# A change to a kernel

A Trainium2 kernel in raw Bass. Each change is traced through the code before it is run; then its result is given, and at the end why.

## The inputs

From the reference program:

~~~python
D_MODEL = 1024
BATCH = 1
SEQ = 1024
DEPTH = 1
GRID_W = 64
CTX_LEN = 256
D_SSD = D_MODEL
SSD_HEADDIM = 64
SSD_HEADS = D_SSD // SSD_HEADDIM
SSD_GROUPS = 4
SSD_HEADS_PER_GROUP = SSD_HEADS // SSD_GROUPS
SSD_STATE = 128
CONV_W = 5
CHUNK = 128
CONV_DIM = D_SSD + 2 * SSD_GROUPS * SSD_STATE
D_FOURIER = D_MODEL // 2
FOURIER_GROUPS = 4
FOURIER_CH = D_FOURIER // FOURIER_GROUPS
D_MIX = D_SSD + D_FOURIER
D_PROJ = D_SSD + CONV_DIM + 2 * SSD_HEADS + D_FOURIER
N_EXPERT_GROUPS = 4
EXPERTS_PER_GROUP = 8
N_EXPERTS = N_EXPERT_GROUPS * EXPERTS_PER_GROUP
TOP_K_INNER = 2
D_EXPERT = D_MODEL // 2
EXPERT_BLOCK = 128
EPS = 1e-6
SSM_WIDTH = D_MODEL // 2
SSM_GROUP_CH = 16
SSM_GROUPS = SSM_WIDTH // SSM_GROUP_CH
SSM_STATE = 64
SGU_WIDTH = D_MODEL // 2
SGU_HEADS = 8
SGU_HEAD_DIM = SGU_WIDTH // SGU_HEADS
SGU_CHUNK = 128
IN_WIDTH = SSM_WIDTH + 2 * SGU_WIDTH
N_GROUPS = 4
N_EXPERTS_2 = N_GROUPS * EXPERTS_PER_GROUP
TOP_K = 2
D_FF_EXPERT = D_MODEL // 2
def setup_inputs(seed=0):
    out = dict(first_inputs(seed))
    for name, value in second_inputs(seed + 1).items():
        if name != "x":
            out[name + "_2"] = value
    return out
def setup_inputs(seed=0):
    import zlib
    import numpy as np
    out = dict(_drawn_inputs(seed))
    spreads = {}
    factors = {}
    for name, (base, spread) in spreads.items():
        noise = np.random.default_rng([zlib.crc32(name.encode()), seed]).standard_normal(out[name].shape)
        drawn = base * np.exp(spread * noise) if base else spread * noise
        out[name] = jnp.asarray(drawn.astype(out[name].dtype))
    for name, factor in factors.items():
        out[name] = (out[name] * factor).astype(out[name].dtype)
    return out
~~~

## The kernel

This version passes the check below. Parts that the changes do not touch are left out, as marked.

~~~python
import math
from contextlib import ExitStack
import concourse.bass as bass
from concourse import mybir
P = 128
D = 1024
SEQ = 1024
T = SEQ // P
J = D // P
N_EXPERTS = 32
# ... lines 11 to 16 stand in the diff
TINY = 1e-37
POOL_DMA_SEMAPHORES = 9
# ... lines 19 to 25 left out
AX = mybir.AxisListType
def bc(ap, n, axis):
    wide = ap.unsqueeze(axis)
    shape = list(wide.shape)
    shape[axis] = n
    return wide.broadcast_to(shape)
def moe_phase(nc, tag, x_in, mod, norm_w, w_rg, b_rg, w_re, b_re, w_gate, w_up, w_down, yrows, pool_dma, keep):
# ... lines 33 to 36 left out
    NE, NG = w_gate.shape[0], w_re.shape[0]
    EG = NE // NG
    NF = w_gate.shape[2]
# ... lines 40 to 45 stand in the diff
        def sem(name):
            return ctx.enter_context(nc.semaphore(f"{tag}_{name}"))
        def kept(name, shape, dt=F32):
            return keep.enter_context(nc.sbuf_tensor(f"{tag}_{name}", shape, dt))
        X, ident = kept("X", [P, T, D]), kept("ident", [P, P])
        gate1, gate2, ss, rstd = (kept(n, [P, T]) for n in ("gate1", "gate2", "ss", "rstd"))
        pos1, pos2 = kept("pos1", [P, T], I32), kept("pos2", [P, T], I32)
        NB = NPAIR + 2
        NHI = NB * PAIR // SB
        WF = J // 2 * NF
        idx_a, idx_b = (sb(n, [P, NB], I32) for n in ("idxa", "idxb"))
        idx_w, first = sb("idxw", [P, NB], I32), sb("first", [P, 1], I32)
# ... lines 58 to 67 left out
        with ExitStack() as c2:
            def sb2(name, shape, dt=F32):
                return c2.enter_context(nc.sbuf_tensor(f"{tag}_{name}", shape, dt))
# ... lines 71 to 86 left out
            iota_p = sb2("iota_p", [P, 1])
            tokf = sb2("tokf", [P, T])
            iota_s = sb2("iota_s", [P, NHI])
# ... lines 90 to 111 left out
            nbig, nsml = sb2("nbig", [P, NE]), sb2("nsml", [P, NE])
            thr = sb2("thr", [P, NE])
            onese = sb2("onese", [P, NE])
            bend, send = sb2("bend", [P, NE]), sb2("send", [P, NE])
            bst, sst = sb2("bst", [P, NE]), sb2("sst", [P, NE])
            sbase, bbase = sb2("sbase", [P, NE]), sb2("bbase", [P, NE])
            half, npair, over, gain = (sb2(n, [P, 1]) for n in ("half", "npair", "over", "gain"))
# ... lines 119 to 122 left out
            early = sb2("early", [P, NE])
# ... lines 124 to 130 stand in the diff
            ps_l = ps2("ps_l", [P, T, 64])
            ps_q = ps2("ps_q", [P, 2, 512])
            ps_r, ps_c = (ps_q[:, 0, h * T * NE:(h + 1) * T * NE].rearrange("p (t e) -> p t e", e=NE) for h in range(2))
            ps_f = ps_q[:, 1, 0:2 * NB].rearrange("p (c i) -> p c i", c=2)
            ps_e = ps_q[:, 0, 0:NB]
# ... lines 136 to 159 left out
            with nc.Block() as block:
                @block.sync
                def _(sp):
# ... lines 163 to 179 left out
                    for r in range(RXS):
# ... lines 181 to 186 stand in the diff
                                   allow_small_or_imprecise_dtypes=True).then_inc(s_const, 1)
                    nc.gpsimd.iota(tokf[:, :], [[P, T]], base=-PAD, channel_multiplier=1,
                                   allow_small_or_imprecise_dtypes=True).then_inc(s_const, 1)
                    nc.gpsimd.iota(iota_s[:, :], [[1, NHI]], base=0, channel_multiplier=0,
# ... lines 191 to 302 left out
                def _(v):
                    n = [0]
                    def link(ins):
                        n[0] += 1
                        ins.then_inc(s_d, 1)
                        v.wait_ge(s_d, n[0])
# ... lines 309 to 377 left out
                    link(nc.vector.scalar_tensor_tensor(out=nbig[:, :], in0=cnt[:, :], scalar=SB + 0.5, in1=nbig[:, :],
                                                        op0=ALU.is_gt, op1=ALU.mult))
                    link(nc.vector.tensor_scalar(nbig[:, 0:1], nbig[:, 0:1], 1.0, None, ALU.max))
                    link(nc.vector.tensor_scalar(thr[:, :], nbig[:, :], float(P), None, ALU.mult))
                    link(nc.vector.tensor_tensor(nsml[:, :], cnt[:, :], thr[:, :], ALU.is_gt))
                    link(nc.vector.memset(nsml[:, 1:2], 1.0))
                    for n_, end, st in ((nbig, bend, bst), (nsml, send, sst)):
                        link(nc.vector.tensor_tensor_scan(end[:, :], onese[:, :], n_[:, :], 0.0, ALU.mult, ALU.add))
                        link(nc.vector.tensor_tensor(st[:, :], end[:, :], n_[:, :], ALU.subtract))
                    n_big, n_sml = bend[:, NE - 1:NE], send[:, NE - 1:NE]
                    v.sem_inc(s_step, 1)
                    link(nc.vector.tensor_tensor(half[:, :], n_big, n_sml, ALU.add))
                    link(nc.vector.tensor_scalar(half[:, :], half[:, :], 0.5, 0.25, ALU.mult, ALU.add))
# ... lines 391 to 397 stand in the diff
                    link(nc.vector.tensor_scalar(sbase[:, :], sbase[:, :], gain[:, 0:1], over[:, 0:1], ALU.mult, ALU.add))
                    link(nc.vector.scalar_tensor_tensor(out=sbase[:, :], in0=sst[:, :], scalar=float(PAIR), in1=sbase[:, :],
                                                        op0=ALU.mult, op1=ALU.add))
                    link(nc.vector.tensor_tensor(sbase[:, :], sbase[:, :], thr[:, :], ALU.subtract))
                    link(nc.vector.tensor_scalar(bbase[:, :], bst[:, :], float(PAIR), None, ALU.mult))
# ... lines 403 to 407 left out
                    link(nc.vector.scalar_tensor_tensor(out=place[:, :, :], in0=place[:, :, :], scalar=float(PAIR - P),
# ... lines 409 to 414 left out
                    for Mk, pos in ((M1, pos1), (M2, pos2)):
                        link(nc.vector.tensor_tensor(pr[:, :, :], Mk[:, :, :], slot[:, :, :], ALU.mult))
                        link(nc.vector.tensor_reduce(posf[:, :], pr[:, :, :], AX.X, ALU.add))
# ... lines 418 to 422 left out
                        link(nc.vector.scalar_tensor_tensor(out=pl[:, :], in0=ph[:, :], scalar=-float(SB), in1=posf[:, :],
                                                            op0=ALU.mult, op1=ALU.add))
                        link(nc.vector.tensor_tensor(ol[:, k, :, :], bc(iota_s[:, 0:SB], T, 1), bc(pl[:, :], SB, 2), ALU.is_equal))
# ... lines 426 to 432 stand in the diff
                    link(nc.vector.tensor_scalar(upper[:, :], iota_p[:, :], SB - 0.5, 2.0 * PAD, ALU.is_gt, ALU.add))
                    v.wait_ge(s_ft, 1)
# ... lines 435 to 458 stand in the diff
    return X, ident, gate1, gate2, ss, rstd, pos1, pos2, s_ga
def mixed_moe(nc, tag, mix, mod, norm_w, w_rg, b_rg, w_re, b_re, w_gate, w_up, w_down, final_w, x_out, yrows, pool_dma):
# ... lines 461 to 464 left out
    NE, NG = w_gate.shape[0], w_re.shape[0]
    EG = NE // NG
    NF = w_gate.shape[2]
# ... lines 468 to 473 stand in the diff
        def sem(name):
            return ctx.enter_context(nc.semaphore(f"{tag}_{name}"))
        X = sb("X", [P, T, D])
        ident = sb("ident", [P, P])
        NB = NPAIR + 2
        NHI = NB * PAIR // SB
        gate1, gate2, ss, rstd = (sb(n, [P, T]) for n in ("gate1", "gate2", "ss", "rstd"))
        pos1, pos2 = sb("pos1", [P, T], I32), sb("pos2", [P, T], I32)
        idx_a, idx_b = (sb(n, [P, NB], I32) for n in ("idxa", "idxb"))
        idx_w, first = sb("idxw", [P, NB], I32), sb("first", [P, 1], I32)
# ... lines 484 to 498 left out
        with ExitStack() as c2:
            size = [4 * (D + D // 2 + 12 * WF)]
            def sb2(name, shape, dt=F32):
                size[0] += 4 * math.prod(shape[1:])
                return c2.enter_context(nc.sbuf_tensor(f"{tag}_{name}", shape, dt))
# ... lines 504 to 510 left out
            nbig, nsml, thr, bend, send, bst, sst, sbase, bbase, early = (
                sb2(n, [P, NE]) for n in ("nbig", "nsml", "thr", "bend", "send", "bst", "sst", "sbase", "bbase", "early"))
# ... lines 513 to 519 stand in the diff
            xs = sb2("xs", [P, RXS, D])
            xT = sb2("xT", [P, J, P])
# ... lines 522 to 527 left out
            iota_e, iota_p = sb2("iota_e", [P, NE]), sb2("iota_p", [P, 1])
            tokf, iota_s = sb2("tokf", [P, T]), sb2("iota_s", [P, NHI])
# ... lines 530 to 551 left out
            with nc.Block() as block:
                @block.sync
                def _(sp):
# ... lines 555 to 575 left out
                        sp.dma_start(w_b[p][:, :], piece_b(1, p)).then_inc(s_wb[p], 16)
                    for r in range(RXS):
# ... lines 578 to 583 stand in the diff
                                   allow_small_or_imprecise_dtypes=True).then_inc(s_const, 1)
                    nc.gpsimd.iota(tokf[:, :], [[P, T]], base=-PAD, channel_multiplier=1,
                                   allow_small_or_imprecise_dtypes=True).then_inc(s_const, 1)
                    nc.gpsimd.iota(iota_s[:, :], [[1, NHI]], base=0, channel_multiplier=0,
# ... lines 588 to 702 left out
                def _(v):
                    n = [0]
                    def link(ins):
                        n[0] += 1
                        ins.then_inc(s_d, 1)
                        v.wait_ge(s_d, n[0])
# ... lines 709 to 776 left out
                    link(nc.vector.scalar_tensor_tensor(out=nbig[:, :], in0=ps_n, scalar=SB + 0.5, in1=nbig[:, :],
                                                        op0=ALU.is_gt, op1=ALU.mult))
                    link(nc.vector.tensor_scalar(nbig[:, 0:1], nbig[:, 0:1], 1.0, None, ALU.max))
                    link(nc.vector.tensor_scalar(thr[:, :], nbig[:, :], float(P), None, ALU.mult))
                    link(nc.vector.tensor_tensor(nsml[:, :], ps_n, thr[:, :], ALU.is_gt))
                    link(nc.vector.memset(nsml[:, 1:2], 1.0))
                    for n_, end, st in ((nbig, bend, bst), (nsml, send, sst)):
                        link(nc.vector.tensor_tensor_scan(end[:, :], onese[:, :], n_[:, :], 0.0, ALU.mult, ALU.add))
                        link(nc.vector.tensor_tensor(st[:, :], end[:, :], n_[:, :], ALU.subtract))
                    n_big, n_sml = bend[:, NE - 1:NE], send[:, NE - 1:NE]
                    v.sem_inc(s_step, 1)
                    link(nc.vector.tensor_tensor(half[:, :], n_big, n_sml, ALU.add))
                    link(nc.vector.tensor_scalar(half[:, :], half[:, :], 0.5, 0.25, ALU.mult, ALU.add))
# ... lines 790 to 796 stand in the diff
                    link(nc.vector.tensor_scalar(sbase[:, :], sbase[:, :], gain[:, 0:1], over[:, 0:1], ALU.mult, ALU.add))
                    link(nc.vector.scalar_tensor_tensor(out=sbase[:, :], in0=sst[:, :], scalar=float(PAIR), in1=sbase[:, :],
                                                        op0=ALU.mult, op1=ALU.add))
                    link(nc.vector.tensor_tensor(sbase[:, :], sbase[:, :], thr[:, :], ALU.subtract))
                    link(nc.vector.tensor_scalar(bbase[:, :], bst[:, :], float(PAIR), None, ALU.mult))
# ... lines 802 to 806 left out
                    link(nc.vector.scalar_tensor_tensor(out=place[:, :, :], in0=place[:, :, :], scalar=float(PAIR - P),
# ... lines 808 to 813 left out
                    for Mk, pos in ((M1, pos1), (M2, pos2)):
# ... lines 815 to 821 left out
                        link(nc.vector.scalar_tensor_tensor(out=pl[:, :], in0=ph[:, :], scalar=-float(SB), in1=posf[:, :],
                                                            op0=ALU.mult, op1=ALU.add))
                        link(nc.vector.tensor_tensor(ol[:, k, :, :], bc(iota_s[:, 0:SB], T, 1), bc(pl[:, :], SB, 2), ALU.is_equal))
                        nc.vector.tensor_tensor(oh[:, k, :, :], bc(iota_s[:, :], T, 1), bc(ph[:, :], NHI, 2), ALU.is_equal)
# ... lines 826 to 828 left out
                    link(nc.vector.tensor_reduce(sg[:, :], eg[:, :, :], AX.X, ALU.add))
                    link(nc.vector.scalar_tensor_tensor(out=den[:, :], in0=e2[:, :], scalar=1.0, in1=sg[:, :],
# ... lines 831 to 837 stand in the diff
                    link(nc.vector.tensor_scalar(upper[:, :], iota_p[:, :], SB - 0.5, 2.0 * PAD, ALU.is_gt, ALU.add))
                    v.wait_ge(s_ft, 1)
# ... lines 840 to 863 stand in the diff
        moe_tail(nc, tag, sem, X, x_a, ident, ss, rstd, gate1, gate2, pos1, pos2, yrows, s_ga, final_w, out_t)
# ... lines 865 to 928 left out
def moe_tail(nc, tag, sem, X, x_a, ident, ss, rstd, gate1, gate2, pos1, pos2, yrows, s_ga, final_w, out_t):
    NF = D // 2
    with ExitStack() as c2:
        def sb2(name, shape, dt=F32):
            return c2.enter_context(nc.sbuf_tensor(f"{tag}_{name}", shape, dt))
# ... lines 934 to 950 left out
        with nc.Block() as block:
            @block.gpsimd
            def _(pool):
                for t in range(T):
                    if t >= GA:
                        pool.wait_ge(s_cm, t - GA + 1)
                    pool.indirect_dma_start(ya[:, t % GA, :], None, yrows,
                                            bass.IndirectOffsetOnAxis(ap=pos1[:, t:t + 1], axis=0)).then_inc(s_ga[t % GA], 16)
                    pool.indirect_dma_start(yc[:, t % GA, :], None, yrows,
                                            bass.IndirectOffsetOnAxis(ap=pos2[:, t:t + 1], axis=0)).then_inc(s_ga[t % GA], 16)
# ... lines 961 to 963 left out
                def link(ins):
                    n[0] += 1
                    ins.then_inc(s_v, 1)
                    v.wait_ge(s_v, n[0])
# ... lines 968 to 1009 left out
            def _(sp):
                sp.dma_start(frow[:, :], final_w.partition_broadcast(P)).then_inc(s_row, 16)
                for t in range(T):
                    sp.wait_ge(s_f, t + 1)
                    sp.dma_start(out_t[t], X[:, t, :]).then_inc(s_out, 16)
                sp.wait_ge(s_out, 16 * T)
def expert_pairs(nc, tag, w_a, w_b, s_wa, s_wb, wide, idx_w, piece_b, NE, NF, xr_dram, xr_half, blk_dram, yrows, ident, s_xb, sem, idx_a, idx_b, x_a, x_b, g2):
# ... lines 1017 to 1020 left out
    with ExitStack() as ctx:
# ... lines 1022 to 1041 left out
        s_used = sem("used")
# ... lines 1043 to 1054 left out
            def _(sp):
                n = pairs(sp)
                sp.sem_inc(s_used, 6)
                sp.sem_inc(s_wl, 6)
                with sp.Fori(1, n) as i:
                    e_b = sp.value_load(blk_dram[0:1, bass.ds(4 * i + 1, 1)], min_val=0, max_val=NE - 1)
                    for p in range(4):
                        sp.wait_ge(s_used, 6 * i + p + 1)
                        sp.dma_start(w_b[p][:, :], piece_b(e_b, p)).then_inc(s_wb[p], 16)
                    for p in (4, 5):
                        sp.wait_ge(s_used, 6 * i + p + 1)
                        sp.dma_start(w_b[p][:, :], piece_b(e_b, p)).then_inc(s_wb[p], 16)
# ... lines 1067 to 1290 left out
        self.engine, self.semaphore, self.n = engine, semaphore, 0
# ... lines 1292 to 1313 left out
            def _(sp):
                for i, (g, j) in enumerate(steps):
                    if i >= R:
                        sp.wait_ge(s_mm, i - R + 1)
                    sp.dma_start(ring[:, i % R, :, :].rearrange("p q n -> p (q n)"),
                                 w_v[:, j, g * NQ4 * 512:(g + 1) * NQ4 * 512]).then_inc(s_w[i % R], 16)
# ... lines 1320 to 1334 left out
            def _(pe):
                pe.wait_ge(s_silu, 1)
                for i, (g, j) in enumerate(steps):
                    pe.wait_ge(s_w[i % R], 16 * (i // R + 1))
                    for q in range(NQ4):
                        last = nc.tensor.matmul(acc[q * CG:q * CG + n_r, g, :], sg[:, :, j], ring[:, i % R, q, :],
                                                start=(j == 0), stop=(j == J - 1))
                    last.then_inc(s_mm, 1)
            @block.vector
            def _(v):
                v.wait_ge(s_b, 16 * NQ4)
                for g in range(G3):
                    v.wait_ge(s_mm, J * (g + 1))
                    for q in range(NQ4):
                        r = slice(q * CG, q * CG + n_r)
                        nc.vector.tensor_tensor(row[r, g, :], acc[r, g, :], row[r, g, :], ALU.add).then_inc(s_row, 1)
# ... lines 1351 to 1373 left out
        for k, (_, w, _, out) in enumerate(parts):
# ... lines 1375 to 1385 left out
        for k, (_, w, b, _) in enumerate(parts):
# ... lines 1387 to 1464 left out
H, G, HD, NS, CW = 16, 4, 64, 128, 5
# ... lines 1466 to 1471 left out
def mixer1_in(nc, x_t, c_t, mod, norm1, w_v, conv_w, conv_b, ssd_norm, dt_bias, a_log, ident, masks, cwb, bT, cT,
# ... lines 1473 to 1476 left out
    NCH, RO = F0 + G, 3
# ... lines 1478 to 1561 left out
            def _(pool):
                nc.gpsimd.memset(ONE[:, :], 1.0).then_inc(s_one, 1)
                nc.gpsimd.memset(zrow, 0.0).then_inc(s_zr, 1)
                pool.wait_ge(s_one, 1)
                for tile, op, sign in ((ident, ALU.is_equal, 1), (LE_, ALU.is_ge, 1), (GT, ALU.is_gt, -1),
                                       (GE, ALU.is_ge, -1), (LT, ALU.is_gt, 1)):
                    nc.gpsimd.affine_select(out=tile[:, :], in_=ONE[:, :], compare_op=op, fill=0.0, base=0,
                                            pattern=[[sign, P]], channel_multiplier=-sign).then_inc(s_mask, 1)
                conv_buffers_free(pool)
                mod_clear(pool)
# ... lines 1572 to 2193 left out
def fourier(nc, f_dram, fh, fl, w_four, dft, rot, mod_parts):
    C, NB = G * P, 2
    CB = C // NB
    with ExitStack() as ctx:
# ... lines 2198 to 2203 left out
        used = list(nc.released_uncleared_semaphores)
# ... lines 2205 to 2219 left out
        with nc.Block() as block:
            @block.gpsimd
            def _(pool):
                mod_clear(pool)
                pool.sem_clear(range(min(used), max(used) + 1))
            @block.sync
            def _(sp):
                sp.dma_start(tab[:, :, :], dft).then_inc(s_in, 16)
                sp.dma_start(wf[:, :, :], w_four.rearrange("g c d -> c g d")).then_inc(s_in, 16)
                for g in range(G):
                    sp.dma_start(fT[:, g, :], f_dram[:, g, :]).then_inc(s_f[g], 16)
                sp.dma_start(rt[:, :, :, :], rot).then_inc(s_rt, 16)
                mod_load(sp)
                mod_store(sp)
            @block.tensor
            def _(pe):
# ... lines 2236 to 2255 left out
                for g in range(G):
                    pe.wait_ge(s_g, g * NB // G + 1)
# ... lines 2258 to 2270 left out
            def _(act):
                mod_silu(act)
                for u in range(2 * G):
                    g, t = u // 2, slice(u % 2 * (T // 2), (u % 2 + 1) * (T // 2))
                    act.wait_ge(s_u, u + 1)
                    nc.scalar.activation(ab[:, 0, t, g * P:(g + 1) * P], p_u[:, u % 2, :, 0, :], ACT.Copy).then_inc(s_ev, 1)
                    nc.scalar.activation(ab[:, 1, t, g * P:(g + 1) * P], p_u[:, u % 2, :, 1, :], ACT.Copy, scale=-1.0).then_inc(s_ev, 1)
                for g in range(G):
                    act.wait_ge(s_o, g + 1)
                    nc.scalar.activation(fh[:, g, :].rearrange("p (n k) -> p k n", k=T), p_f[:, g % 2, :, :], ACT.Copy).then_inc(s_oe, 1)
            @block.vector
            def _(v):
# ... lines 2283 to 2289 left out
                def butterflies(n):
                    v.wait_ge(s_ev, 4 * G // NB * (n + 1))
# ... lines 2292 to 2334 left out
        for u, (src, _, _) in enumerate(units):
# ... lines 2336 to 2339 left out
        for u, (_, high, _) in enumerate(units):
# ... lines 2341 to 2343 left out
        for u, (_, high, low) in enumerate(units):
# ... lines 2345 to 2385 left out
            def _(sp):
                for u in range(len(units)):
                    if u >= R:
                        sp.wait_ge(s_lo, u - R + 1)
                    sp.dma_start(source(u)[1], source(u)[0]).then_inc(s_raw[u % R], 16)
                    if u == R:
                        sp.dma_start(grow[:, :], gate.partition_broadcast(P)).then_inc(s_g, 16)
                for t in range(T):
                    if t >= RX:
                        sp.wait_ge(s_o[t % RX], 16 * (t // RX))
                    sp.dma_start(xb[t % RX][:, :], x_rows(t)).then_inc(s_x[t % RX], 16)
# ... lines 2397 to 2514 left out
            def _(sp):
                sp.dma_start(dst, src).then_inc(s_st, 16)
                sp.wait_ge(s_st, 16)
# ... lines 2518 to 2560 left out
def merge(nc, ya_dram, gates, w_a, w_b, m_dram, ahead, X):
    with ExitStack() as ctx:
# ... lines 2563 to 2591 left out
        with nc.Block() as block:
            @block.sync
            def _(sp):
                split_sync(sp)
                for i, (m, h) in enumerate(steps):
                    if i >= 4:
                        sp.wait_ge(s_o[i % 4], 16 * (i // 4))
                    for k in range(2):
                        sp.dma_start(gs[:, i % 4, k, :], gates[k][m][:, h * 512:(h + 1) * 512]).then_inc(s_g[i % 4], 16)
# ... lines 2601 to 2620 left out
            def _(v):
                split_vector(v)
                link = Chain(v, s_v)
                for i, (m, h) in enumerate(steps):
                    v.wait_ge(s_mm, i + 1)
                    v.wait_ge(s_g[i % 4], 32 * (i // 4 + 1))
                    link(nc.vector.tensor_tensor(gs[:, i % 4, :, :], acc[:, i % 4, :, :], gs[:, i % 4, :, :], ALU.mult))
                    nc.vector.tensor_tensor(gs[:, i % 4, 0, :], gs[:, i % 4, 0, :], gs[:, i % 4, 1, :], ALU.add).then_inc(s_m, 1)
            @block.scalar
            def _(act):
                split_scalar(act)
                for i, (m, h) in enumerate(steps):
                    act.wait_ge(s_m, i + 1)
                    act.dma_start(m_dram[:, m, h * 512:(h + 1) * 512], gs[:, i % 4, 0, :]).then_inc(s_o[i % 4], 16)
                for r in range(4):
                    act.wait_ge(s_o[r], 16 * len(range(r, len(steps), 4)))
def load(nc, tag, dst, src):
    with nc.semaphore(f"{tag}_s") as s_ld:
        with nc.Block() as block:
            @block.sync
            def _(sp):
# ... lines 2642 to 2648 stand in the diff
    L0 = G0 + 2 * D // P
    NCH, NB = L0 + M2, G0 + 2
    w_v = w_in.rearrange("(p j) n -> p j n", j=J)
    wg_v = w_gate.rearrange("(p j) n -> p j n", j=J)
    wl_v = w_glu.rearrange("(k p) n -> p k n", p=P)
# ... lines 2654 to 2669 left out
    with ExitStack() as ctx:
# ... lines 2671 to 2720 left out
        def gate(act, n, g):
# ... lines 2722 to 2727 left out
            act.dma_start(gates[m // 8][m % 8][:, g * 512:(g + 1) * 512], ob[:, o % RO, :]).then_inc(s_o[o % RO], 16)
        with ExitStack() as st:
# ... lines 2730 to 2778 left out
                    pe.wait_ge(s_td, Q_V + q - 4 - Q_X + 1)
# ... lines 2780 to 2785 stand in the diff
                        for y, pos in ((ya, pos1), (yc, pos2)):
                            pool.indirect_dma_start(y[:, t % GA, :], None, yrows,
# ... lines 2788 to 2793 left out
                    nc.gpsimd.affine_select(out=tril[:, :], in_=ones[:, :], compare_op=ALU.is_ge, fill=0.0, base=0,
# ... lines 2795 to 2800 left out
                def _(sp):
# ... lines 2802 to 2805 left out
                    sp.dma_start(brow[2 * D // P:NR, :], b_glu.rearrange("(m p) -> m p", p=P)).then_inc(s_cin, 16)
                    for c, src in enumerate((norm1, mod[D:2 * D], mod[0:D])):
                        sp.dma_start(col[:, c, :], src.rearrange("(p j) -> p j", j=J)).then_inc(s_par, 16)
                    sp.dma_start(frow, final_w.partition_broadcast(P)).then_inc(t_row, 16)
# ... lines 2810 to 2815 left out
                    sp.dma_start(ws[:, :, :], sgu_w.rearrange("h t s -> t h s")).then_inc(s_w, 16)
                    sp.dma_start(lg[:, :], ln_g.partition_broadcast(P)).then_inc(s_l, 16)
                    sp.dma_start(lb[:, :], ln_b.partition_broadcast(P)).then_inc(s_l, 16)
# ... lines 2819 to 2821 left out
                    for r in range(2):
                        sp.dma_start(bsb[r * SHD:(r + 1) * SHD, :, :],
                                     sgu_b.rearrange("(m r) t -> r m t", r=2)[r].partition_broadcast(SHD)).then_inc(s_bs, 16)
# ... lines 2825 to 2833 left out
                    for h in range(2):
                        sp.wait_ge(s_yb, T // 2 * (h + 1))
                        sp.dma_start(yb_dram[:, :, h * 512:(h + 1) * 512], uch[:, :, h * 512:(h + 1) * 512]).then_inc(s_zf, 16)
# ... lines 2837 to 3170 left out
        with ExitStack() as st:
# ... lines 3172 to 3211 left out
            with nc.Block() as block:
                @block.gpsimd
                def _(pool):
                    for n in range(NB + 2, NCH):
                        low(pool, n)
                @block.sync
                def _(sp):
# ... lines 3219 to 3237 left out
                    for m in range(M2):
                        sp.wait_ge(s_ya, 2 * (m + 1))
                        sp.dma_start(ya_dram[:, m, :], yo[:, m % 2, :]).then_inc(s_yo[m % 2], 16)
# ... lines 3241 to 3465 left out
def mixer2_phase(nc, h_in, mod, norm1, w_in, w_gate, b_gate, a_re, a_im, b_re, b_im, c_re, c_im, d_skip, log_step,
                 w_glu, b_glu, ln_g, ln_b, sgu_w, sgu_b, w_a, w_b, w_out, combine, keep, yrows, final_w):
    h_t = h_in.rearrange("(t p) d -> t p d", p=P)
    yb_dram = nc.dram_tensor("x2_yb", (P, M2, SEQ), F32, kind="Internal").ap()
# ... lines 3470 to 3488 stand in the diff
        run_blocks(nc, i, out, pool_dma)
def run_blocks(nc, i, out, pool_dma):
    mod1 = nc.dram_tensor("mod1", (2, 6 * D), F32, kind="Internal").ap()
    yrows = nc.dram_tensor("yrows", (NPAIR * PAIR, D), F32, kind="Internal").ap()
# ... lines 3493 to 3495 left out
    mixer1_phase(nc, i["x"][0], i["ctx"][0], mod1, *(i[n][0] for n in (
        "norm1", "w_in", "conv_w", "conv_b", "dt_bias", "a_log", "d_skip", "ssd_norm", "w_four", "w_out")),
# ... lines 3498 to 3513 stand in the diff
def kernel(**inputs):
# ... lines 3515 to 3521 left out
    for name, a in list(inputs.items()) + [("dft", dft), ("rot", rot)]:
# ... lines 3523 to 3529 left out
~~~

## The check

Each version is built for the chip and then run in the instruction-level simulator with its race detector on. The run must end, and the outputs must be finite and agree with the reference within bounds. A version can fail by a data race, a semaphore race, a deadlock, NaN or inf, wrong values, a read of memory that it has not written, or a refusal by the build. The simulator fills memory that was never written with NaN and refuses most reads of bytes that still belong to an earlier tile.

## Change 1, to the kernel above

~~~diff
--- before.py
+++ after.py
@@ -11,6 +11,7 @@
 SB = 64
 PAIR = P + SB
 NPAIR = 32
+MID = 10
 EPS = 1e-6
 NEG = -1e30
 ROUND = 1.5 * 2.0 ** 23
@@ -40,6 +41,7 @@
     JF = NF // P
     s_xb, s_ga, s_wa = pool_dma[0:2], pool_dma[2:6], pool_dma[6:9]
     xr_half = xr_dram.rearrange("s (h d) -> (s h) d", h=2)
+    stale = stale_semaphores(nc)
     with ExitStack() as ctx:
         def sb(name, shape, dt=F32):
             return ctx.enter_context(nc.sbuf_tensor(f"{tag}_{name}", shape, dt))
@@ -124,7 +126,8 @@
             later = sb2("later", [P, 1])
             isbig, upper = sb2("isbig", [P, 1]), sb2("upper", [P, 1])
             spread, weight, again = (sb2(n, [P, NB]) for n in ("spread", "weight", "again"))
-            filled = sb2("filled", [P, 1])
+            filled, room, hole, closed, past = (sb2(n, [P, 1]) for n in ("filled", "room", "hole", "closed", "past"))
+            behind, empty = sb2("behind", [P, NE]), sb2("empty", [P, NB])
             idf = sb2("idf", [P, 4])
             ids = sb2("ids", [P, 4], I32)
             ps_t = ps2("ps_t", [P, 2, J, P])
@@ -181,6 +184,7 @@
                         sp.wait_ge(s_sr[r], 16 * (T // RXS))
                 @block.gpsimd
                 def _(pool):
+                    clear_semaphores(pool, stale)
                     nc.gpsimd.iota(iota_e[:, :], [[1, NE]], base=0, channel_multiplier=0,
                                    allow_small_or_imprecise_dtypes=True).then_inc(s_const, 1)
                     nc.gpsimd.iota(iota_p[:, :], [[0, 1]], base=0, channel_multiplier=1,
@@ -391,7 +395,15 @@
                     link(nc.vector.tensor_scalar(half[:, :], half[:, :], ROUND, None, ALU.add))
                     link(nc.vector.tensor_scalar(half[:, :], half[:, :], -ROUND, None, ALU.add))
                     link(nc.vector.tensor_tensor(npair[:, :], half[:, :], n_big, ALU.max))
-                    link(nc.vector.tensor_tensor(over[:, :], n_big, npair[:, :], ALU.subtract))
+                    link(nc.vector.tensor_tensor(room[:, :], npair[:, :], n_big, ALU.subtract))
+                    link(nc.vector.tensor_scalar(behind[:, :], bst[:, :], float(MID), None, ALU.is_ge))
+                    link(nc.vector.scalar_tensor_tensor(out=bst[:, :], in0=behind[:, :], scalar=room[:, 0:1], in1=bst[:, :],
+                                                        op0=ALU.mult, op1=ALU.add))
+                    link(nc.vector.tensor_tensor(behind[:, :], behind[:, :], nbig[:, :], ALU.mult))
+                    link(nc.vector.tensor_reduce(hole[:, :], behind[:, :], AX.X, ALU.add))
+                    link(nc.vector.tensor_tensor(hole[:, :], n_big, hole[:, :], ALU.subtract))
+                    link(nc.vector.tensor_tensor(closed[:, :], hole[:, :], room[:, :], ALU.add))
+                    link(nc.vector.tensor_tensor(over[:, :], hole[:, :], npair[:, :], ALU.subtract))
                     link(nc.vector.tensor_scalar(over[:, :], over[:, :], float(PAIR), None, ALU.mult))
                     link(nc.vector.tensor_scalar(gain[:, :], over[:, :], -1.0, float(P), ALU.mult, ALU.add))
                     link(nc.vector.tensor_scalar(sbase[:, :], sst[:, :], npair[:, 0:1], None, ALU.is_lt))
@@ -426,7 +438,12 @@
                         nc.vector.tensor_tensor(oh[:, k, :, :], bc(iota_s[:, :], T, 1), bc(ph[:, :], NHI, 2), ALU.is_equal)
                         nc.vector.tensor_tensor(ol[:, k, :, :], ol[:, k, :, :], bc(tokf[:, :], SB, 2), ALU.mult).then_inc(s_pos, 1)
                         v.wait_ge(s_pos, k + 1)
-                    link(nc.vector.tensor_scalar(early[:, :], bend[:, :], iota_p[:, 0:1], None, ALU.is_le))
+                    link(nc.vector.tensor_scalar(past[:, :], iota_p[:, :], closed[:, 0:1], -1.0, ALU.is_ge, ALU.mult))
+                    link(nc.vector.scalar_tensor_tensor(out=isbig[:, :], in0=iota_p[:, :], scalar=hole[:, 0:1], in1=past[:, :],
+                                                        op0=ALU.is_lt, op1=ALU.subtract))
+                    link(nc.vector.scalar_tensor_tensor(out=past[:, :], in0=past[:, :], scalar=room[:, 0:1], in1=iota_p[:, :],
+                                                        op0=ALU.mult, op1=ALU.add))
+                    link(nc.vector.tensor_scalar(early[:, :], bend[:, :], past[:, 0:1], None, ALU.is_le))
                     link(nc.vector.tensor_reduce(idf[:, 0:1], early[:, :], AX.X, ALU.add))
                     link(nc.vector.tensor_scalar(early[:, :], send[:, :], iota_p[:, 0:1], None, ALU.is_le))
                     link(nc.vector.tensor_reduce(idf[:, 1:2], early[:, :], AX.X, ALU.add))
@@ -435,24 +452,27 @@
                     nc.vector.tensor_scalar(idx_a[:, :], ps_f[:, 0, :], float(PAD), None, ALU.add).then_inc(s_fi, 1)
                     nc.vector.tensor_scalar(idx_b[:, :], ps_f[:, 1, :], 2.0, upper[:, 0:1], ALU.mult, ALU.add).then_inc(s_fi, 1)
                     link(nc.vector.tensor_scalar(later[:, :], iota_p[:, :], npair[:, 0:1], None, ALU.add))
-                    link(nc.vector.tensor_tensor(later[:, :], later[:, :], n_big, ALU.subtract))
+                    link(nc.vector.tensor_tensor(later[:, :], later[:, :], hole[:, :], ALU.subtract))
                     link(nc.vector.tensor_scalar(early[:, :], send[:, :], later[:, 0:1], None, ALU.is_le))
                     link(nc.vector.tensor_reduce(idf[:, 3:4], early[:, :], AX.X, ALU.add))
-                    link(nc.vector.tensor_tensor(isbig[:, :], iota_p[:, :], n_big, ALU.is_lt))
                     link(nc.vector.tensor_tensor(idf[:, 0:1], idf[:, 0:1], idf[:, 3:4], ALU.subtract))
                     link(nc.vector.scalar_tensor_tensor(out=idf[:, 0:1], in0=idf[:, 0:1], scalar=isbig[:, 0:1], in1=idf[:, 3:4],
                                                         op0=ALU.mult, op1=ALU.add))
-                    link(nc.vector.tensor_scalar(idf[:, 0:2], idf[:, 0:2], float(NE - 1), None, ALU.min))
+                    link(nc.vector.tensor_scalar(idf[:, 1:2], idf[:, 1:2], float(NE - 1), None, ALU.min))
                     link(nc.vector.tensor_copy(idf[:, 2:3], npair[:, :]))
                     nc.vector.tensor_copy(ids[:, :], idf[:, :]).then_inc(s_blk, 1)
                     nc.vector.tensor_scalar(spread[:, :], ident[:, 0:NB], idf[:, 0:1], None, ALU.mult).then_inc(s_spread, 1)
                     v.wait_ge(s_we, 1)
                     link(nc.vector.tensor_scalar(weight[:, :], ps_e, float(P), iota_p[:, 0:1], ALU.mult, ALU.add))
                     link(nc.vector.tensor_tensor(again[:, 1:NB], weight[:, 1:NB], weight[:, 0:NB - 1], ALU.is_equal))
-                    link(nc.vector.tensor_scalar(filled[:, :], n_sml, n_big, npair[:, 0:1], ALU.add, ALU.subtract))
-                    link(nc.vector.tensor_tensor(filled[:, :], filled[:, :], n_big, ALU.max))
+                    link(nc.vector.tensor_scalar(filled[:, :], n_sml, npair[:, 0:1], 0.0, ALU.subtract, ALU.max))
+                    link(nc.vector.tensor_tensor(filled[:, :], filled[:, :], hole[:, :], ALU.add))
                     link(nc.vector.scalar_tensor_tensor(out=again[:, 1:NB], in0=iota_s[:, 1:NB], scalar=filled[:, 0:1],
                                                         in1=again[:, 1:NB], op0=ALU.is_ge, op1=ALU.add))
+                    link(nc.vector.scalar_tensor_tensor(out=again[:, 1:NB], in0=iota_s[:, 1:NB], scalar=npair[:, 0:1],
+                                                        in1=again[:, 1:NB], op0=ALU.is_ge, op1=ALU.add))
+                    link(nc.vector.tensor_scalar(empty[:, :], iota_s[:, 0:NB], closed[:, 0:1], None, ALU.is_ge))
+                    link(nc.vector.tensor_tensor(again[:, 1:NB], again[:, 1:NB], empty[:, 1:NB], ALU.subtract))
                     link(nc.vector.scalar_tensor_tensor(out=idx_w[:, 1:NB], in0=again[:, 1:NB], scalar=8.0 * NE * P,
                                                         in1=weight[:, 1:NB], op0=ALU.mult, op1=ALU.add))
         expert_pairs(nc, tag, w_a, w_b, s_wa, s_wb, wide, idx_w, piece_b, NE, NF, xr_dram, xr_half, blk_dram, yrows, ident, s_xb, sem, idx_a, idx_b, x_a, x_b, mod[5 * D:6 * D])
@@ -468,6 +488,7 @@
     JF = NF // P
     s_xb, s_ga, s_wa = pool_dma[0:2], pool_dma[2:6], pool_dma[6:9]
     xr_half = xr_dram.rearrange("s (h d) -> (s h) d", h=2)
+    stale = stale_semaphores(nc)
     with ExitStack() as ctx:
         def sb(name, shape, dt=F32):
             return ctx.enter_context(nc.sbuf_tensor(f"{tag}_{name}", shape, dt))
@@ -513,7 +534,8 @@
             half, npair, over, gain, later, isbig, upper = (
                 sb2(n, [P, 1]) for n in ("half", "npair", "over", "gain", "later", "isbig", "upper"))
             spread, weight, again = (sb2(n, [P, NB]) for n in ("spread", "weight", "again"))
-            filled = sb2("filled", [P, 1])
+            filled, room, hole, closed, past = (sb2(n, [P, 1]) for n in ("filled", "room", "hole", "closed", "past"))
+            behind, empty = sb2("behind", [P, NE]), sb2("empty", [P, NB])
             idf, ids = sb2("idf", [P, 4]), sb2("ids", [P, 4], I32)
             if mixed_bytes > size[0]:
                 sb2("pad", [P, (mixed_bytes - size[0]) // 4])
@@ -578,6 +600,7 @@
                         sp.wait_ge(s_sr[r], 16 * (T // RXS))
                 @block.gpsimd
                 def _(pool):
+                    clear_semaphores(pool, stale)
                     nc.gpsimd.iota(iota_e[:, :], [[1, NE]], base=0, channel_multiplier=0,
                                    allow_small_or_imprecise_dtypes=True).then_inc(s_const, 1)
                     nc.gpsimd.iota(iota_p[:, :], [[0, 1]], base=0, channel_multiplier=1,
@@ -790,7 +813,15 @@
                     link(nc.vector.tensor_scalar(half[:, :], half[:, :], ROUND, None, ALU.add))
                     link(nc.vector.tensor_scalar(half[:, :], half[:, :], -ROUND, None, ALU.add))
                     link(nc.vector.tensor_tensor(npair[:, :], half[:, :], n_big, ALU.max))
-                    link(nc.vector.tensor_tensor(over[:, :], n_big, npair[:, :], ALU.subtract))
+                    link(nc.vector.tensor_tensor(room[:, :], npair[:, :], n_big, ALU.subtract))
+                    link(nc.vector.tensor_scalar(behind[:, :], bst[:, :], float(MID), None, ALU.is_ge))
+                    link(nc.vector.scalar_tensor_tensor(out=bst[:, :], in0=behind[:, :], scalar=room[:, 0:1], in1=bst[:, :],
+                                                        op0=ALU.mult, op1=ALU.add))
+                    link(nc.vector.tensor_tensor(behind[:, :], behind[:, :], nbig[:, :], ALU.mult))
+                    link(nc.vector.tensor_reduce(hole[:, :], behind[:, :], AX.X, ALU.add))
+                    link(nc.vector.tensor_tensor(hole[:, :], n_big, hole[:, :], ALU.subtract))
+                    link(nc.vector.tensor_tensor(closed[:, :], hole[:, :], room[:, :], ALU.add))
+                    link(nc.vector.tensor_tensor(over[:, :], hole[:, :], npair[:, :], ALU.subtract))
                     link(nc.vector.tensor_scalar(over[:, :], over[:, :], float(PAIR), None, ALU.mult))
                     link(nc.vector.tensor_scalar(gain[:, :], over[:, :], -1.0, float(P), ALU.mult, ALU.add))
                     link(nc.vector.tensor_scalar(sbase[:, :], sst[:, :], npair[:, 0:1], None, ALU.is_lt))
@@ -831,7 +862,12 @@
                                                         op0=ALU.add, op1=ALU.mult))
                     link(nc.vector.reciprocal(gate1[:, :], den[:, :]))
                     link(nc.vector.tensor_tensor(gate2[:, :], gate1[:, :], e2[:, :], ALU.mult))
-                    link(nc.vector.tensor_scalar(early[:, :], bend[:, :], iota_p[:, 0:1], None, ALU.is_le))
+                    link(nc.vector.tensor_scalar(past[:, :], iota_p[:, :], closed[:, 0:1], -1.0, ALU.is_ge, ALU.mult))
+                    link(nc.vector.scalar_tensor_tensor(out=isbig[:, :], in0=iota_p[:, :], scalar=hole[:, 0:1], in1=past[:, :],
+                                                        op0=ALU.is_lt, op1=ALU.subtract))
+                    link(nc.vector.scalar_tensor_tensor(out=past[:, :], in0=past[:, :], scalar=room[:, 0:1], in1=iota_p[:, :],
+                                                        op0=ALU.mult, op1=ALU.add))
+                    link(nc.vector.tensor_scalar(early[:, :], bend[:, :], past[:, 0:1], None, ALU.is_le))
                     link(nc.vector.tensor_reduce(idf[:, 0:1], early[:, :], AX.X, ALU.add))
                     link(nc.vector.tensor_scalar(early[:, :], send[:, :], iota_p[:, 0:1], None, ALU.is_le))
                     link(nc.vector.tensor_reduce(idf[:, 1:2], early[:, :], AX.X, ALU.add))
@@ -840,24 +876,27 @@
                     nc.vector.tensor_scalar(idx_a[:, :], ps_f[:, 0, :], float(PAD), None, ALU.add).then_inc(s_fi, 1)
                     nc.vector.tensor_scalar(idx_b[:, :], ps_f[:, 1, :], 2.0, upper[:, 0:1], ALU.mult, ALU.add).then_inc(s_fi, 1)
                     link(nc.vector.tensor_scalar(later[:, :], iota_p[:, :], npair[:, 0:1], None, ALU.add))
-                    link(nc.vector.tensor_tensor(later[:, :], later[:, :], n_big, ALU.subtract))
+                    link(nc.vector.tensor_tensor(later[:, :], later[:, :], hole[:, :], ALU.subtract))
                     link(nc.vector.tensor_scalar(early[:, :], send[:, :], later[:, 0:1], None, ALU.is_le))
                     link(nc.vector.tensor_reduce(idf[:, 3:4], early[:, :], AX.X, ALU.add))
-                    link(nc.vector.tensor_tensor(isbig[:, :], iota_p[:, :], n_big, ALU.is_lt))
                     link(nc.vector.tensor_tensor(idf[:, 0:1], idf[:, 0:1], idf[:, 3:4], ALU.subtract))
                     link(nc.vector.scalar_tensor_tensor(out=idf[:, 0:1], in0=idf[:, 0:1], scalar=isbig[:, 0:1], in1=idf[:, 3:4],
                                                         op0=ALU.mult, op1=ALU.add))
-                    link(nc.vector.tensor_scalar(idf[:, 0:2], idf[:, 0:2], float(NE - 1), None, ALU.min))
+                    link(nc.vector.tensor_scalar(idf[:, 1:2], idf[:, 1:2], float(NE - 1), None, ALU.min))
                     link(nc.vector.tensor_copy(idf[:, 2:3], npair[:, :]))
                     nc.vector.tensor_copy(ids[:, :], idf[:, :]).then_inc(s_blk, 1)
                     nc.vector.tensor_scalar(spread[:, :], ident[:, 0:NB], idf[:, 0:1], None, ALU.mult).then_inc(s_spread, 1)
                     v.wait_ge(s_we, 1)
                     link(nc.vector.tensor_scalar(weight[:, :], ps_e, float(P), iota_p[:, 0:1], ALU.mult, ALU.add))
                     link(nc.vector.tensor_tensor(again[:, 1:NB], weight[:, 1:NB], weight[:, 0:NB - 1], ALU.is_equal))
-                    link(nc.vector.tensor_scalar(filled[:, :], n_sml, n_big, npair[:, 0:1], ALU.add, ALU.subtract))
-                    link(nc.vector.tensor_tensor(filled[:, :], filled[:, :], n_big, ALU.max))
+                    link(nc.vector.tensor_scalar(filled[:, :], n_sml, npair[:, 0:1], 0.0, ALU.subtract, ALU.max))
+                    link(nc.vector.tensor_tensor(filled[:, :], filled[:, :], hole[:, :], ALU.add))
                     link(nc.vector.scalar_tensor_tensor(out=again[:, 1:NB], in0=iota_s[:, 1:NB], scalar=filled[:, 0:1],
                                                         in1=again[:, 1:NB], op0=ALU.is_ge, op1=ALU.add))
+                    link(nc.vector.scalar_tensor_tensor(out=again[:, 1:NB], in0=iota_s[:, 1:NB], scalar=npair[:, 0:1],
+                                                        in1=again[:, 1:NB], op0=ALU.is_ge, op1=ALU.add))
+                    link(nc.vector.tensor_scalar(empty[:, :], iota_s[:, 0:NB], closed[:, 0:1], None, ALU.is_ge))
+                    link(nc.vector.tensor_tensor(again[:, 1:NB], again[:, 1:NB], empty[:, 1:NB], ALU.subtract))
                     link(nc.vector.scalar_tensor_tensor(out=idx_w[:, 1:NB], in0=again[:, 1:NB], scalar=8.0 * NE * P,
                                                         in1=weight[:, 1:NB], op0=ALU.mult, op1=ALU.add))
         expert_pairs(nc, tag, w_a, w_b, s_wa, s_wb, wide, idx_w, piece_b, NE, NF, xr_dram, xr_half, blk_dram, yrows, ident, s_xb, sem, idx_a, idx_b, x_a, x_b, mod[5 * D:6 * D])
@@ -2642,7 +2681,7 @@
                 sp.dma_start(dst, src).then_inc(s_ld, 16)
                 sp.wait_ge(s_ld, 16)
 def mixer2_front(nc, h_t, mod, norm1, w_in, w_gate, b_gate, a_re, a_im, b_re, b_im, c_re, c_im, d_skip, log_step,
-                 w_glu, b_glu, ln_g, ln_b, sgu_w, sgu_b, combine, yrows, final_w, ya_dram, yb_dram, gates, area, ahead):
+                 w_glu, b_glu, ln_g, ln_b, sgu_w, sgu_b, combine, yrows, final_w, ya_dram, yb_dram, gates, area, ahead, stale):
     X, ident, gate1, gate2, ss1, rstd1, pos1, pos2, s_ga = combine
     NF = D // 2
     U0, A0, G0 = M2, 2 * M2, 3 * M2
@@ -2780,6 +2819,7 @@
             with nc.Block() as block:
                 @block.gpsimd
                 def _(pool):
+                    clear_semaphores(pool, stale)
                     def gathered(t):
                         if t >= GA:
                             pool.wait_ge(t_cm, t - GA + 1)
@@ -3470,19 +3510,25 @@
     ya_dram = nc.dram_tensor("x2_ya", (P, M2, SEQ), F32, kind="Internal").ap()
     m_dram = nc.dram_tensor("x2_m", (P, D // P, SEQ), F32, kind="Internal").ap()
     gates = nc.dram_tensor("x2_gates", (2, D // P, P, SEQ), F32, kind="Internal").ap()
+    stale = stale_semaphores(nc)
     with keep, ExitStack() as both:
         area = both.enter_context(nc.sbuf_tensor("x2_area", [P, 2, J, SEQ], F32R))
         ahead = branch_ahead(nc, both, area, combine[0], yb_dram, w_b)
         mixer2_front(nc, h_t, mod, norm1, w_in, w_gate, b_gate, a_re, a_im, b_re, b_im, c_re, c_im, d_skip, log_step,
-                     w_glu, b_glu, ln_g, ln_b, sgu_w, sgu_b, combine, yrows, final_w, ya_dram, yb_dram, gates, area, ahead)
+                     w_glu, b_glu, ln_g, ln_b, sgu_w, sgu_b, combine, yrows, final_w, ya_dram, yb_dram, gates, area, ahead, stale)
         merge(nc, ya_dram, gates, w_a, w_b, m_dram, ahead, combine[0])
     return mixed_output(nc, m_dram, w_out.rearrange("(m p) n -> p m n", p=P), lambda t: h_t[t], mod[2 * D:3 * D])
-def free_semaphores(nc):
-    used = list(nc.released_uncleared_semaphores)
-    with nc.Block() as block:
-        @block.gpsimd
-        def _(pool):
-            pool.sem_clear(range(min(used), max(used) + 1))
+def stale_semaphores(nc):
+    return list(nc.released_uncleared_semaphores)
+def clear_semaphores(pool, numbers):
+    runs = []
+    for n in sorted(numbers):
+        if runs and n == runs[-1][1] + 1:
+            runs[-1][1] = n
+        else:
+            runs.append([n, n])
+    for a, b in runs:
+        pool.sem_clear(range(a, b + 1))
 def two_blocks(nc, i, out):
     with ExitStack() as ctx:
         pool_dma = [ctx.enter_context(nc.semaphore(f"pool_dma{k}")) for k in range(2 * POOL_DMA_SEMAPHORES)]
@@ -3498,16 +3544,13 @@
         i["dft"], i["rot"], yrows, stage[0],
         (i["c"][0], i["w_mod"][0][:, 2 * D:], i["b_mod"][0][2 * D:], mod1[0:1, 2 * D:]),
         [(i["c_2"][0], i["w_ada_2"][0], i["b_ada_2"][0], mod2)])
-    free_semaphores(nc)
     keep = ExitStack()
     combine = moe_phase(nc, "m1", stage[0], mod1[0], *(i[n][0] for n in (
         "norm2", "w_rg", "b_rg", "w_re", "b_re", "w_eg", "w_eu", "w_ed")), yrows, pool_dma[:POOL_DMA_SEMAPHORES], keep)
-    free_semaphores(nc)
     mix = mixer2_phase(nc, stage[1], mod2[0], *(i[n + "_2"][0] for n in (
         "norm1_g", "w_in", "w_gate", "b_gate", "ssm_a_re", "ssm_a_im", "ssm_b_re", "ssm_b_im", "ssm_c_re", "ssm_c_im",
         "ssm_d", "ssm_log_step", "w_glu", "b_glu", "sgu_ln_g", "sgu_ln_b", "sgu_w", "sgu_b", "w_branch_a", "w_branch_b",
         "w_out")), combine, keep, yrows, i["final_norm"])
-    free_semaphores(nc)
     mixed_moe(nc, "m2", mix, mod2[0], *(i[n + "_2"][0] for n in (
         "norm2_g", "w_router_group", "b_router_group", "w_router_expert", "b_router_expert", "w1", "w3", "w2")),
         i["norm_f_g_2"], out[0], yrows, pool_dma[POOL_DMA_SEMAPHORES:])
~~~

### Trace

1. The diff by hunk, in order.
 - A constant `MID = 10`.
 - `moe_phase`: `stale = stale_semaphores(nc)` before any of that phase's semaphores is made.
 - `moe_phase`: [P,1] tiles `room, hole, closed, past`, [P,NE] `behind`, [P,NB] `empty`.
 - `moe_phase`, Pool: `clear_semaphores(pool, stale)` before the iotas.
 - `moe_phase`, Vector: `bst` shifted, `over` built from `hole`.
 - `moe_phase`, Vector: `isbig` and a shifted index `past` made before `early`.
 - `moe_phase`, Vector: `later`, the clamp on `idf`, `filled`, `again`, `empty`.
 - `mixed_moe`: the same hunks, with the tiles ahead of the pad.
 - `mixer2_front`: a `stale` argument, cleared at the head of its Pool body.
 - `mixer2_phase`: captures `stale`; the helpers replace `free_semaphores`; its three calls go.

2. New tiles. The small ones add 4·4 + 128 + 136 = 280 bytes per partition. In `mixed_moe` they go through `sb2`, which adds to `size[0]` before `mixed_bytes > size[0]` is tested, so the pad shrinks or disappears. The full SBUF total cannot be formed from the printed lines; growth is small.

3. First uses. `room` is written before `behind*room`. `behind` is written before each of its reads. `hole` is written by `tensor_reduce` before it is subtracted from `n_big`. `closed` follows `hole`. `past` and `isbig` precede `early` and the `idf` arithmetic. `empty` is written over 0:NB, then read over 1:NB. `again` is first written over 1:NB by `is_equal`, and only that range is touched. Every added Vector instruction is in `link`, which increments `s_d` and waits for the count. The Trainium skill's Vector engine page warns that the pipeline drain does not make a same-engine read-after-write safe; here each result has its semaphore wait. The counter `n[0]` is computed, so added and removed links need no constant adjusted.

4. Operands. All are SBUF [P,1], [P,NE] or [P,NB] fp32 starting at partition 0. A pointer scalar with an immediate, as in `closed[:, 0:1], -1.0`, has its two scalars in fp32. The in-place updates use the same pattern in and out, so no element is overwritten before its own read.

5. Placement of big blocks. Take n_big = 14 and n_sml = 24. Then half = 38·0.5 + 0.25 = 19.25, rounding to 19; npair = 19 and room = 5. Suppose single-block experts: those with bst 10..13 have `behind` = 1 and move to 15..18. An expert with nbig = 0 may also be marked, but `behind*nbig` drops it from the sum. hole = 14 − 4 = 10, closed = 15. Big pairs are 0..9 and 15..18, and the opening 10..14 has five slots. An expert whose several blocks straddle 10 has bst below 10 and stays whole, so hole would then exceed 10; the sum covers this.

6. Small placement. over = (10 − 19)·192 and gain = 128 − over. For sst below 19, gain + over = 128, giving row 128 + 192·sst. For sst = 19, over + 192·19 = 192·10, the opening's first A slot; sst = 23 gives pair 14. Does the overflow exceed the opening? n_sml − npair = 5 = room. With an odd total, say 37, half is 18.75, which rounds to 19, so one slot is unfilled. If npair = n_big, room is 0 and n_sml cannot exceed npair.

7. The table on the reading side must agree. At pair 9: past = 9, isbig = 1, and `early` counts `bend <= 9`. At pair 10: past = 10, isbig = 0, later = 10 + 19 − 10 = 19, so idf column 0 is the expert of small 19. At pair 15: the first operation gives −1, isbig = 0 − (−1) = 1, past = 15 − 5 = 10, which matches the unshifted `bend`. Pair 18 looks up 13. At pair 19: past = 14 = n_big, so all ends count and column 0 is NE = 32. Writer and table agree.

8. The clamp now covers column 1 only. Can column 0 equal to 32 do harm? It reaches `weight` through `spread`. At pairs from npair up, `again` is same + 1 + 1 − 1, at least 1, so `idx_w` is lifted by 8·NE·P, as skipped loads were before. At an unfilled slot, `filled` ≤ i < closed, `again` is at least 1, again skipped. At pair 15, same + 1 − 1 = same: it loads unless pair 14 held the same expert. If pair 14 was unfilled its weight came from 32, which cannot equal a real expert, so the load is not wrongly suppressed. The printed `value_load` uses `4 * i + 1`, column 1, which is still clamped. Whether any left-out line loads column 0 is not shown.

9. Pair 0 is preloaded by special paths. `nbig[:, 0:1]` is at least 1 and bst of expert 0 is 0, so `behind` is 0 there, hole ≥ 1, and pair 0 remains expert 0. `nsml`, `send` and `sst` are untouched, so the B side of every pair is unchanged.

10. Left-out consumers of `bst` between lines 403 and 414: printed `bbase` is bst·PAIR, made after the shift. `place` scales inside an expert by PAIR − P, which needs contiguous blocks of one expert, and each expert moves whole.

11. Semaphores. Could a clear hit a semaphore that this phase uses? In `moe_phase` and `mixed_moe` the list is captured before `sem` runs and names released, uncleared numbers. `fourier` in the passing code keeps such numbers out of use until its Pool body clears them beside running engines, so new semaphores are other numbers. In `mixer2_phase` the capture precedes `branch_ahead` and the first Pool body; numbers released in between are merely not listed. `clear_semaphores` breaks the sorted list at gaps: [3,4,7] gives 3..4 and 7..7, so a live semaphore inside a gap, `pool_dma` for instance, is not cleared. An empty list clears nothing.

12. The removed blocks carried only a Pool clear. The clears now run at the start of the next phase's Pool body, after the preceding block ended, the same ordering point against earlier waits. Later users of those numbers sit in later blocks. The remaining cost is that first blocks allocate before reuse is possible; the skill gives 256 semaphores per core, of which some are reserved, and the count in use cannot be formed from the printed lines.

13. Weighing. Indices on the writing and reading sides agree at pairs 0, 9, 10, 14, 15, 18 and 19, and skipped loads stay skipped. The riskiest access is the clear alongside live semaphores; it is closed by capturing `stale` before allocation and by the run splitting. Residual risk lies in the semaphore total and an unprinted column-0 reader. A pass is forecast.

Verdict before the run: it passes the check (chance of passing: 77 in 100).

### Result

The version failed with a semaphore race.

~~~text
SemaphoreRace: SP (I-7011) increments semaphore 187:m1_x0 from 0 to 16 but is not ordered after Pool (I-7054), which cleared it: on hardware the increment may land before that and be discarded.
~~~

## Trying a fix

The message gives semaphore 187 to m1_x0: SP's I-7011 adds 16, and Pool's I-7054 cleared 187 with no order between them. The prefix m1 and the numbering place both likely in the first block of `moe_phase`, where Pool runs `clear_semaphores(pool, stale)`. That call clears listed numbers only, so 187 was listed before `sem` took it: the allocator evidently hands out released, uncleared numbers, which step 11 denied. Removing `free_semaphores(nc)` before the phase set this off. Each reused number needs its clear finished before any engine uses it. Listing after allocation would leave old counts in reused numbers. A Pool block of its own inside `stale_semaphores`, called before the allocations, supplies the order. One edit also covers `mixer2_phase` and `mixed_moe`, which have the same slip.

~~~diff
--- before.py
+++ after.py
@@ -3520,5 +3520,9 @@
     return mixed_output(nc, m_dram, w_out.rearrange("(m p) n -> p m n", p=P), lambda t: h_t[t], mod[2 * D:3 * D])
 def stale_semaphores(nc):
-    return list(nc.released_uncleared_semaphores)
+    with nc.Block() as block:
+        @block.gpsimd
+        def _(pool):
+            clear_semaphores(pool, list(nc.released_uncleared_semaphores))
+    return []
 def clear_semaphores(pool, numbers):
     runs = []
~~~

The clear again ends in a block of its own before each of the three phases allocates, as in the passing kernel, and the later in-body calls receive an empty list. The split runs still spare live numbers such as `pool_dma`. No semaphore or tile is added. What remains is a fault that the race hid: the moved big blocks, or a left-out reader of column 0 of `ids`, which can now hold 32. The traced arithmetic agrees, so a pass is likely. Chance of passing: 85 in 100.

The patched version passed the check.

The run confirms that a clear finished in a block of its own before each phase allocates removes the reported race; the patched version was not run on a chip. It cures the fault and gives up the clear's overlap with the phase's first block, so the semaphore half of the change is largely taken back. The in-body `clear_semaphores(pool, stale)` calls now do nothing and could go. That `mixer2_phase` and `mixed_moe` also reused listed numbers was not shown: no run tested their clears alone.

## Why change 1 failed

The deciding rule is the message's: when a released semaphore is reused, an increment by its new user must be ordered after the clear of its old count. The Trainium skill's architecture page supports it: engines run in parallel and synchronize only through semaphores. Before the change, `free_semaphores` cleared in a Block that ended before the phase began, so no engine of the phase could increment a number ahead of its clear; that ordering at the boundary is inferred from the passes.

By the message, a chip could discard the 16, and a wait for it would then likely never be met (not run).

The trace in hindsight. Step 11 went wrong: "so new semaphores are other numbers". It took from `fourier` that released, uncleared numbers stay out of use until the clear, which no printed line states. The printed order gave reason for doubt. `moe_phase` takes `stale` before any allocation of its own. A list copied first cannot drop a number handed out afterwards. Splitting the list into runs protects only numbers outside the list.

Step 12 says "the same ordering point against earlier waits". That covers the old users only. It passed over what the removed Block gave the new phase: a boundary between Pool's clear and SP's first increments. Its "Later users of those numbers sit in later blocks" is refuted by `m1_x0`. So is its "first blocks allocate before reuse is possible". Step 13 repeats the error by citing the early capture as protection.

The routing steps 5 to 10 recount correctly, and the patched version keeps that routing code.

To carry over. When a semaphore clear moves from a Block of its own into the body of the next phase, check whether any number in its list can be allocated between capture and clear. If so, look for a wait or a block boundary that puts every other engine's first increment of that number, and its first wait on it, after the clear; a wait ahead of the clear could be met by the old count.
